# A change to a kernel

A Trainium2 kernel in Tile for eight cores. Each change is traced through the code before it is run; then its result is given, and at the end why.

## The inputs

From the reference program:

~~~python
D_MODEL = 1024
BATCH = 1
SEQ = 512
DEPTH = 2
GRID_W = 64
CTX_LEN = 256
FOUR_GROUPS = 4
FOUR_GROUP_W = D_MODEL // 16
FOUR_WIDTH = FOUR_GROUPS * FOUR_GROUP_W
RET_HEADS = 4
RET_HEAD_DIM = (3 * D_MODEL // 8) // 4
RET_WIDTH = RET_HEADS * RET_HEAD_DIM
NA_HEADS = 6
NA_HEAD_DIM = (3 * D_MODEL // 8) // 6
NA_WIDTH = NA_HEADS * NA_HEAD_DIM
PROJ_WIDTH = FOUR_WIDTH + 4 * RET_WIDTH + 3 * NA_WIDTH
SPLIT_IDX = (FOUR_WIDTH,
             FOUR_WIDTH + RET_WIDTH,
             FOUR_WIDTH + 2 * RET_WIDTH,
             FOUR_WIDTH + 3 * RET_WIDTH,
             FOUR_WIDTH + 4 * RET_WIDTH,
             FOUR_WIDTH + 4 * RET_WIDTH + NA_WIDTH,
             FOUR_WIDTH + 4 * RET_WIDTH + 2 * NA_WIDTH)
RET_CHUNK = 128
NA_WIN_ROWS = 8
NA_WIN_COLS = 16
NA_QBLOCK_COLS = 16
NA_KBLOCK_COLS = NA_QBLOCK_COLS + NA_WIN_COLS
D_FF = ((8 * D_MODEL // 3 + 255) // 256) * 256
ROPE_BASE = 10000.0
NORM_EPS = 1e-6
NEG_INF = -1e30
_drawn_inputs = setup_float32
def setup_float32(seed: int = 0) -> dict:
    key = jax.random.key(0)
    ks = jax.random.split(key, 20)
    nrm = lambda k, shape, s: jax.random.normal(k, shape, jnp.float32) * s
    gamma0 = 1.0 - 2.0 ** (-5.0 - np.arange(RET_HEADS))
    logit0 = jnp.asarray(np.log(gamma0 / (1.0 - gamma0)).astype(np.float32))
    return {
        "x": nrm(ks[0], (BATCH, SEQ, D_MODEL), 1.0),
        "c": nrm(ks[1], (BATCH, D_MODEL), 1.0),
        "ctx": nrm(ks[2], (BATCH, CTX_LEN, D_MODEL), 1.0),
        "c_ctx": nrm(ks[3], (D_MODEL,), 1.0),
        "w_ada": nrm(ks[4], (DEPTH, D_MODEL, 6 * D_MODEL), 0.5 * D_MODEL ** -0.5),
        "b_ada": nrm(ks[5], (DEPTH, 6 * D_MODEL), 0.01),
        "g_mix": 1.0 + nrm(ks[6], (DEPTH, D_MODEL), 0.05),
        "w_in": nrm(ks[7], (DEPTH, D_MODEL, PROJ_WIDTH), D_MODEL ** -0.5),
        "ret_decay_logit": logit0[None, None, :] + nrm(ks[8], (DEPTH, 2, RET_HEADS), 0.1),
        "ret_norm_g": 1.0 + nrm(ks[9], (DEPTH, RET_WIDTH), 0.05),
        "w_four": nrm(ks[10], (DEPTH, FOUR_WIDTH, FOUR_WIDTH), FOUR_WIDTH ** -0.5),
        "na_rpb": nrm(ks[11], (DEPTH, NA_HEADS, 2 * NA_WIN_ROWS - 1, 2 * NA_WIN_COLS - 1), 0.1),
        "w_out": nrm(ks[12], (DEPTH, D_MODEL, D_MODEL), D_MODEL ** -0.5),
        "g_ffn": 1.0 + nrm(ks[13], (DEPTH, D_MODEL), 0.05),
        "w1": nrm(ks[14], (DEPTH, D_MODEL, D_FF), D_MODEL ** -0.5),
        "w3": nrm(ks[15], (DEPTH, D_MODEL, D_FF), D_MODEL ** -0.5),
        "w2": nrm(ks[16], (DEPTH, D_FF, D_MODEL), D_FF ** -0.5),
        "g_final": 1.0 + nrm(ks[17], (D_MODEL,), 0.05),
    }
def setup_float32(seed=0):
    import zlib
    import numpy as np
    out = dict(_drawn_inputs(seed))
    spreads = {}
    factors = {'b_ada': 3.607, 'g_mix': 2.967, 'ret_norm_g': 6.584, 'na_rpb': 8.0, 'g_ffn': 6.245}
    for name, (base, spread) in spreads.items():
        noise = np.random.default_rng([zlib.crc32(name.encode()), seed]).standard_normal(out[name].shape)
        drawn = base * np.exp(spread * noise) if base else spread * noise
        out[name] = jnp.asarray(drawn.astype(out[name].dtype))
    for name, factor in factors.items():
        out[name] = (out[name] * factor).astype(out[name].dtype)
    return out
def setup_inputs():
    return {k: jnp.asarray(v).astype(jnp.bfloat16) for k, v in setup_float32(0).items()}
~~~

## The kernel

This version passes the check below.

~~~python
import numpy as np
import ml_dtypes
import concourse.bass as bass
from concourse import mybir
from concourse.expressions import s_assert_within, smax, smin
BF = mybir.dt.bfloat16
F32 = mybir.dt.float32
I32 = mybir.dt.int32
ACT = mybir.ActivationFunctionType
ALU = mybir.AluOpType
AX = mybir.AxisListType
G8 = [list(range(8))]
D = 1024
NEG = -1e30
EPS = 1e-6
KS = 96 ** -0.5
def input_shard_spec():
    c8 = ("core_a", "core_b", "hbm")
    return {
        "x": (None, None, c8),
        "ctx": (None, None, c8),
        "w_out": (None, None, c8),
        "w1": (None, None, c8),
        "w3": (None, None, c8),
        "w2": (None, c8, None),
        "g_mix": (None, c8),
        "g_ffn": (None, c8),
        "g_final": (c8,),
    }
def _tables():
    bf = ml_dtypes.bfloat16
    p = np.arange(128)
    ident = np.eye(128)
    tok = np.arange(512)
    nat = (tok % 8) * 64 + tok // 8
    row, col = nat // 64, nat % 64
    inv = 10000.0 ** (-np.arange(24) / 24.0)
    ar, ac = inv[:, None] * row[None], inv[:, None] * col[None]
    cos = np.zeros((128, 512)); sin = np.zeros((128, 512))
    cos[:96] = np.concatenate([np.cos(ar), np.cos(ar), np.cos(ac), np.cos(ac)])
    sin[:96] = np.concatenate([np.sin(ar), np.sin(ar), np.sin(ac), np.sin(ac)])
    perm = np.zeros((128, 128))
    for b in (0, 48):
        for i in range(24):
            perm[b + 24 + i, b + i] = -1.0
            perm[b + i, b + 24 + i] = 1.0
    w = np.arange(64)
    aw = 2 * np.pi * np.outer(w, w) / 64
    cw = np.zeros((128, 128))
    cw[:64, :64] = np.cos(aw); cw[:64, 64:] = -np.sin(aw)
    masks = []
    for j, c0 in ((0, 0), (1, 8), (3, 32)):
        cq = 16 * j + p // 8
        ws = np.clip(cq - 8, 0, 48)
        kc = c0 + np.arange(256) // 8
        masks.append((kc[None] >= ws[:, None]) & (kc[None] < ws[:, None] + 16))
    cb = np.concatenate([ident, perm, cw, cos, sin] + [np.where(m, 0.0, NEG) for m in masks], 1).astype(bf)
    nj = np.stack([nat[kb * 128 + p] for kb in range(4)], 1)
    lj = np.stack([p, p + 128], 1)
    m2 = np.stack([p < 64, p >= 64], 1)
    cf = np.concatenate([ident, nj, lj, m2], 1).astype(np.float32)
    def dft(n, pos):
        a = 2 * np.pi * ((pos[:, None] * pos[None]) % n) / n
        t = np.stack([np.cos(a), np.sin(a)], 1) / np.sqrt(n * 64.0)
        return np.ascontiguousarray(t.reshape(n // 128, 128, 2, n).transpose(1, 0, 2, 3)).astype(bf)
    return cb, cf, dft(512, nat), dft(256, np.arange(256))
def kernel(tc, ins, outs):
    nc = tc.nc
    pid = nc.partition_id()
    from contextlib import ExitStack
    es = ExitStack()
    with es:
        const = es.enter_context(tc.sbuf_pool(name="const", bufs=1))
        wp = es.enter_context(tc.sbuf_pool(name="wp", bufs=1))
        wk = es.enter_context(tc.sbuf_pool(name="wk", bufs=2))
        big = es.enter_context(tc.sbuf_pool(name="big", bufs=1))
        rxp = es.enter_context(tc.sbuf_pool(name="rxp", bufs=3))
        ps = es.enter_context(tc.psum_pool(name="ps", bufs=1))
        _body(tc, nc, ins, outs, pid, const, wp, wk, big, rxp, ps)
def _body(tc, nc, ins, outs, pid, const, wp, wk, big, rxp, ps):
    V, S, P, T = nc.vector, nc.scalar, nc.gpsimd, nc.tensor
    b4 = pid % 4
    isb = pid // 4
    bb = smax(pid, 4) - 4
    hs = bb + bb // 2
    qoff = smin(pid, 4) * 96 + isb * 1152 + hs * 64 + 256
    goff = smin(pid, 4) * 96 + bb * 64 + 1408 - isb * 1792
    qoff = s_assert_within(qoff, 256, 2048)[0]
    goff = s_assert_within(goff, 0, 1696)[0]
    hs = s_assert_within(hs, 0, 4)[0]
    cbn, cfn, dln, dcn = _tables()
    cb = const.tile([128, cbn.shape[1]], BF, name="cb")
    cf = const.tile([128, cfn.shape[1]], F32, name="cf")
    tdl = const.tile([128, 4, 2, 512], BF, name="tdl")
    tdc = const.tile([128, 2, 2, 256], BF, name="tdc")
    ident, perm, cw = cb[:, 0:128], cb[:, 128:256], cb[:, 256:384]
    cosT, sinT = cb[:, 384:896], cb[:, 896:1408]
    msk = lambda v: cb[:, 1408 + 256 * v:1664 + 256 * v]
    identf = cf[:, 0:128]
    nj = lambda kb: cf[:, 128 + kb:129 + kb]
    lj = lambda lb: cf[:, 132 + lb:133 + lb]
    hm = lambda h: cf[:, 134 + h:135 + h]
    onesb = const.tile([128, 128], BF, name="onesb")
    onesf = const.tile([128, 128], F32, name="onesf")
    V.memset(onesb[:], 1.0)
    V.memset(onesf[:], 1.0)
    prow = const.tile([14, 128], BF, name="prow")
    prow2 = const.tile([5, 128], BF, name="prow2")
    P.memset(prow2[:], 0.0)
    ld = nc.sync.dma_start
    la = nc.scalar.dma_start
    cbd = nc.inline_tensor(cbn, name="tab_cb")
    nc_cf = nc.inline_tensor(cfn, name="tab_cf")
    cv = const.tile([128, 2, 8], BF, name="cv")
    la(out=cv[:, 0, :], in_=ins["c"][0].rearrange("(p k) -> p k", k=8))
    la(out=cv[:, 1, :], in_=ins["c_ctx"][:].rearrange("(p k) -> p k", k=8))
    la(out=prow[0:12, :], in_=ins["b_ada"][:, :].rearrange("l (j n) -> (l j) n", j=6)[:, bass.ds(pid * 128, 128)])
    la(out=prow[12:14, :], in_=ins["g_mix"][:, :])
    wada = [wp.tile([128, 8, 6, 128], BF, name=f"wada{l}", tag="wada") for l in range(2)]
    def load_ada(l, j0, j1):
        src = ins["w_ada"][l].rearrange("(p k) (j n) -> p k j n", k=8, j=6)
        return [ld(out=wada[l][:, :, j, :], in_=src[:, :, j, bass.ds(pid * 128, 128)]) for j in range(j0, j1)]
    load_ada(0, 0, 2)
    xin = const.tile([128, 6, 128], BF, name="xin")
    ld(out=xin[:, 0:2, :], in_=ins["ctx"][0].rearrange("(t p) f -> p t f", p=128))
    ld(out=xin[:, 2:6, :], in_=ins["x"][0].rearrange("(t p) f -> p t f", p=128))
    csil = const.tile([128, 8, 2], BF, name="csil")
    cth = const.tile([128, 2, 8], F32, name="cth")
    S.activation(cth[:], cv[:], ACT.Tanh, scale=0.5)
    V.tensor_scalar(cth[:], cth[:], 0.5, 0.5, ALU.mult, ALU.add)
    V.tensor_tensor(csil[:], cth[:].rearrange("p v k -> p k v"), cv[:].rearrange("p v k -> p k v"), ALU.mult)
    la(out=cb[:, 0:128], in_=cbd[:, 0:128])
    la(out=cf[:, 128:], in_=nc_cf[:, 128:])
    dk = const.tile([128, 4], BF, name="dk")
    ld(out=dk[:].rearrange("p (l d) -> p l d", l=2),
       in_=ins["ret_decay_logit"][:, :, bass.ds(b4, 1)].rearrange("l d o -> o l d").broadcast_to([128, 2, 2]))
    ld(out=cf[:, 0:128], in_=nc_cf[:, 0:128])
    win = [wp.tile([128, 8, 4, 128], BF, name=f"win{l}", tag="win") for l in range(2)]
    wo = [wp.tile([128, 8, 128], BF, name=f"wo{l}") for l in range(2)]
    woh = [wp.tile([128, 2, 128], BF, name=f"woh{l}") for l in range(2)]
    wtop = [wp.tile([128, 2, 128], BF, name=f"wtop{l}") for l in range(2)]
    wf = [wp.tile([128, 2, 256], BF, name=f"wf{l}") for l in range(2)]
    w1 = [wp.tile([128, 8, 352], BF, name=f"w1{l}", tag="w1") for l in range(2)]
    w3 = [wp.tile([128, 8, 352], BF, name=f"w3{l}", tag="w3") for l in range(2)]
    w2 = [wp.tile([128, 3, 1024], BF, name=f"w2{l}", tag="w2") for l in range(2)]
    for l in range(2):
        P.memset(wo[l][64:128, 0:4, :], 0.0)
        P.memset(woh[l][:], 0.0)
    FULL, HALF = [0, 2, 3, 5], [1, 4]
    def load_win(l):
        v = ins["w_in"][l].rearrange("(k p) c -> p k c", p=128)
        r = [ld(out=win[l][:, :, j, :], in_=v[:, :, bass.ds(qoff + 384 * j, 128)]) for j in range(3)]
        return r + [ld(out=win[l][:, :, 3, :], in_=v[:, :, bass.ds(goff, 128)])]
    def load_wo(l):
        w = ins["w_out"][l]
        r = [ld(out=wo[l][0:96, 0:4, :], in_=w[256:640, :].rearrange("(h p) c -> p h c", p=96))]
        for i in range(4):
            r.append(ld(out=wo[l][0:64, 4 + i, :], in_=w[640 + 64 * FULL[i]:704 + 64 * FULL[i], :]))
        for i in range(2):
            r.append(ld(out=woh[l][0:64, i, :], in_=w[640 + 64 * HALF[i]:704 + 64 * HALF[i], :]))
        r.append(ld(out=wtop[l][:], in_=w[0:256, :].rearrange("(t p) c -> p t c", p=128)))
        r.append(ld(out=wf[l][:], in_=ins["w_four"][l].rearrange("(t p) c -> p t c", p=128)))
        return r
    erow = const.tile([128, 2, 2, 288], BF, name="erow")
    zer = const.tile([128, 288], BF, name="zer")
    P.memset(zer[:], 0.0)
    rown = nc.dram_tensor("rpbown", [2, 2, 15, 32], BF)
    rscr = [nc.dram_tensor(f"rpbscr{i}", [128, 288], BF) for i in range(4)]
    def rpb_spread():
        for i in range(4):
            ld(out=bass.AP(rscr[i], 1, [[2305, 16], [288, 8], [1, 256]]),
               in_=bass.AP(rown, i * 480 + 7 * 32, [[0, 16], [-32, 8], [1, 256]]))
    def rpb_fetch():
        for i in range(4):
            ld(out=erow[:, i // 2, i % 2, :], in_=rscr[i][:, :])
    load_win(0)
    ld(out=prow2[0:2, :], in_=ins["g_ffn"][:, :])
    ld(out=prow2[2:3, :], in_=ins["g_final"][:].unsqueeze(0))
    ld(out=prow2[3:5, 0:96], in_=ins["ret_norm_g"][:, bass.ds(b4 * 96, 96)])
    ld(out=rown[:, :, :, 31:32], in_=zer[0:60, 0:1])
    for l in range(2):
        ld(out=rown[l, :, :, 0:31], in_=ins["na_rpb"][l][bass.ds(hs, 2), :, :])
    for i in range(4):
        ld(out=rscr[i][:, :], in_=zer[:])
    rpb_spread()
    rpb_fetch()
    dep = mybir.DependencyInfo(mybir.DependencyClass.Sync, mybir.DependencyReason.DATA)
    def load_ffn(l, kk):
        v1, v3 = [ins[n][l].rearrange("(k p) c -> p k c", p=128) for n in ("w1", "w3")]
        q = [ld(out=w1[l][:, k:k + kk, :], in_=v1[:, k:k + kk, :]) for k in range(0, 8, kk)]
        q += [ld(out=w3[l][:, k:k + kk, :], in_=v3[:, k:k + kk, :]) for k in range(0, 8, kk)]
        q += [ld(out=w2[l][:, t, :], in_=ins["w2"][l][t * 128:(t + 1) * 128, :]) for t in range(2)]
        return q + [ld(out=w2[l][0:96, 2, :], in_=ins["w2"][l][256:352, :])]
    def pace(q, gate, n):
        for i, x in enumerate(q):
            tc.add_manual_dep(x.ins, (gate if i < n else q[i - n]).ins.name, dep, reason="pace")
    def late_loads(gate):
        q = [ld(out=cb[:, 128:], in_=cbd[:, 128:])]
        q.append(ld(out=tdc[:], in_=nc.inline_tensor(dcn, name="tab_dc")[:, :, :, :]))
        q += load_wo(0)
        q.append(ld(out=tdl[:], in_=nc.inline_tensor(dln, name="tab_dl")[:, :, :, :]))
        q += load_ada(0, 2, 6)
        q += load_ffn(0, 8)
        pace(q, gate, len(q))
    def paced_loads(gate):
        q = []
        hk = [slice(0, 4), slice(4, 8)]
        va = ins["w_ada"][1].rearrange("(p k) (j n) -> p k j n", k=8, j=6)
        vi = ins["w_in"][1].rearrange("(k p) c -> p k c", p=128)
        def ada_(*js):
            for j in js:
                for k in hk:
                    q.append(ld(out=wada[1][:, k, j, :], in_=va[:, k, j, bass.ds(pid * 128, 128)]))
        ada_(0, 1, 4, 5)
        for j in range(4):
            for k in hk:
                q.append(ld(out=win[1][:, k, j, :], in_=vi[:, k, bass.ds(goff if j == 3 else qoff + 384 * j, 128)]))
        ada_(2, 3)
        q.extend(load_wo(1))
        pace(q, gate, 2)
    lnk = const.tile([128, 1], F32, name="lnk")
    P.memset(lnk[:], float(np.log(KS)))
    rowp = const.tile([128, 512], F32, name="rowp")
    delta = const.tile([128, 1280], F32, name="delta")
    P.iota(rowp[:], [[1, 64], [64, 8]], base=0, channel_multiplier=0, allow_small_or_imprecise_dtypes=True)
    P.iota(delta[:, 0:896], [[1, 112], [64, 8]], base=-48, channel_multiplier=0, allow_small_or_imprecise_dtypes=True)
    P.iota(delta[:, 896:1280], [[1, 384]], base=-128, channel_multiplier=-1, allow_small_or_imprecise_dtypes=True)
    P.tensor_scalar(delta[:, 0:896], delta[:, 0:896], nj(0), None, ALU.subtract)
    Bp = [big.tile([128, 2, 3, 256], BF, name=f"Bp{l}") for l in range(2)]
    junk = const.tile([128, 1], F32, name="junk")
    def table(f, src):
        S.activation(junk[:], src, f)
    def mm(name="mm"):
        return ps.tile([128, 512], F32, name="pmm", tag="mm", bufs=3)
    def po():
        return ps.tile([128, 512], F32, name="pso", tag="o", bufs=3)
    def pt(dt=F32):
        n = 512 if dt == F32 else 1024
        return ps.tile([128, n], dt, name="pst", tag="t", bufs=2)
    mhalf = const.tile([128, 2], F32, name="mhalf")
    P.memset(mhalf[:], -0.5)
    def rsqrt(out, in_):
        P.tensor_tensor(out, in_, mhalf[:], ALU.pow)
    def rsqrt_v(out, x):
        y, a, t, m = [wk.tile([128, 2], I32 if i == 0 else F32, name=f"rq{i}", bufs=3)[:] for i in range(4)]
        V.tensor_scalar(y, x.bitcast(I32), -0.5, 1597463007.0, ALU.mult, ALU.add)
        yf = y.bitcast(F32)
        V.tensor_tensor(a, yf, yf, ALU.mult)
        V.tensor_scalar(m, yf, 0.375, None, ALU.mult)
        V.tensor_tensor(t, a, x, ALU.mult)
        V.scalar_tensor_tensor(a, t, -10.0 / 3.0, t, ALU.add, ALU.mult)
        V.scalar_tensor_tensor(out, a, 5.0, m, ALU.add, ALU.mult)
    trig = []
    def exchange(*xs):
        with tc.collective(replica_groups=G8, shared_outs=[x[1] for x in xs], sems=len(xs)) as cc:
            inc = []
            for (kind, dst, src, _), r in zip(xs, cc.sems):
                kw = {"repeat": "R p f -> S p R f"} if kind == "g" else {"rearrange": "R p S f -> S p R f"}
                inc.append(cc.remote_dma_broadcast_einops(dst, src, remote_sem=r, **kw))
                trig.append(cc.last_trigger)
            for (kind, dst, src, _), r, i in zip(xs, cc.sems, inc):
                cc.wait_inc(r, i, acquire=[dst])
        return [x[3] for x in xs]
    pp = const.tile([128, 24], F32, name="pp")
    tp = pt(BF)
    T.transpose(tp[:, 0:14], prow[:], ident[0:14, 0:14])
    V.tensor_copy(pp[:, 0:12], tp[:, 0:12])
    V.tensor_scalar(pp[:, 12:14], tp[:, 12:14], 32.0, None, ALU.mult)
    ada = [const.tile([128, 6, 2], F32, name=f"ada{l}") for l in range(2)]
    gsm = [const.tile([128, 2], F32, name=f"gsm{l}") for l in range(2)]
    gsf = [const.tile([128, 2], F32, name=f"gsf{l}") for l in range(2)]
    def do_ada(l, j0, j1):
        p = pt()
        for j in range(j0, j1):
            for k in range(8):
                T.matmul(p[:, 2 * j:2 * j + 2], lhsT=wada[l][:, k, j, :], rhs=csil[:, k, :], start=k == 0, stop=k == 7)
        for j in range(j0, j1):
            V.tensor_scalar(ada[l][:, j, :], p[:, 2 * j:2 * j + 2], pp[:, 6 * l + j:6 * l + j + 1], None, ALU.add)
        for (j, gs, gi) in ((1, gsm[l], 12 + l), (4, gsf[l], 14 + l)):
            if j0 <= j < j1:
                V.tensor_scalar(gs[:], ada[l][:, j, :], 1.0, pp[:, gi:gi + 1], ALU.add, ALU.mult)
    do_ada(0, 0, 2)
    xr = const.tile([128, 768], F32, name="xr")
    tx = pt(BF)
    for t in range(6):
        T.transpose(tx[:, t * 128:(t + 1) * 128], xin[:, t, :], ident)
    V.tensor_copy(xr[:, 0:256], tx[:, 0:256])
    for t in range(4):
        cp = V.tensor_copy if t < 2 else S.copy
        cp(xr[:, 256:768].rearrange("p (c r) -> p r c", r=8)[:, 2 * t:2 * t + 2, :],
                      tx[:, 256 + t * 128:384 + t * 128].rearrange("p (r c) -> p r c", r=2))
    CH = [(0, 1), (256, 0), (512, 0)]
    def warm(n, src=None):
        src = pays[2][:].bitcast(BF) if src is None else src
        w = pt()
        for i in range(n):
            T.matmul(w[:, 0:256], lhsT=onesb[:], rhs=src[:, 0:256], start=i == 0, stop=i == n - 1)
    def new_pay():
        return wk.tile([128, 131], F32, name="pay", bufs=3)
    last = []
    def prep_x(c, gs, sh, payf):
        c0, v = CH[c]
        x = xr[:, c0:c0 + 256]
        pay = payf[:].bitcast(BF)
        sq = wk.tile([128, 256], BF, name="sq")
        S.activation(sq[:], x, ACT.Square)
        V.tensor_scalar(pay[:, 0:256], x, gs[:, v:v + 1], None, ALU.mult)
        V.tensor_copy(pay[:, 256:258], sh)
        p = pt()
        for t in range(2):
            T.matmul(p[:, t:t + 1], lhsT=sq[:, t * 128:(t + 1) * 128], rhs=onesb[:, 0:1], start=True, stop=True)
        last.append(V.tensor_scalar(payf[:, 129:131], p[:, 0:2], D * EPS / 8, None, ALU.add))
    def xX(payf):
        rx = rxp.tile([128, 8, 131], F32, name="rx", bufs=4)
        return "g", rx[:], payf[:], rx
    def xM(c):
        rm = rxp.tile([128, 8, 384], BF, name="rm", bufs=2)
        return "g", rm[:], mixp[c][:], rm
    def xA(snd):
        rr = rxp.tile([128, 8, 256], BF, name="rr", bufs=2)
        return "a", rr[:], snd[:], rr
    def send_x(c, gs, sh):
        payf = new_pay()
        prep_x(c, gs, sh, payf)
        return exchange(xX(payf))[0]
    evac, mark, hold = [], [None], [None]
    def held(x):
        if hold[0] is not None:
            tc.add_manual_dep(x.ins, hold[0].ins.name, dep, reason="order")
        return x
    def stats(rxf, rsq=None, after=None):
        ss = wk.tile([128, 2], F32, name="ss")
        r = V.tensor_reduce(ss[:], rxf[:, :, 129:131].rearrange("p r t -> p t r"), AX.X, ALU.add)
        if after is not None:
            tc.add_manual_dep(r.ins, after.ins.name, dep, reason="order")
        rs = wk.tile([128, 2], F32, name="rs", bufs=4)
        (rsq or rsqrt)(rs[:], ss[:])
        dg = wk.tile([128, 256], F32, name="dg")
        for t in range(2):
            V.tensor_scalar(dg[:, t * 128:(t + 1) * 128], identf, rs[:, t:t + 1], None, ALU.mult)
        return rs, dg
    def spread(dg):
        p = pt()
        T.matmul(p[:, 0:256], lhsT=onesf[:], rhs=dg[:], start=True, stop=True)
        rb = wk.tile([128, 256], F32, name="rb", bufs=3)
        S.copy(rb[:], p[:, 0:256])
        return rb
    pays = [new_pay() for c in range(3)]
    for c in range(3):
        prep_x(c, gsm[0], ada[0][:, 0, :], pays[c])
    rx1 = exchange(*[xX(p) for p in pays])
    late_loads(trig[2])
    lgt = const.tile([128, 4], F32, name="lgt")
    nlg = const.tile([128, 4], F32, name="nlg")
    ksid = const.tile([128, 128], BF, name="ksid")
    tmp4 = const.tile([128, 4], F32, name="tmp4")
    lg4 = const.tile([128, 12], F32, name="lg4")
    EL = [big.tile([128, 1280 if l == 0 else 896], BF, name=f"EL{l}") for l in range(2)]
    Dx = [big.tile([128, 2, 512], BF, name=f"Dx{l}") for l in range(2)]
    def params():
        tp2 = pt(BF)
        T.transpose(tp2[:, 0:5], prow2[:], ident[0:5, 0:5])
        V.tensor_scalar(pp[:, 14:17], tp2[:, 0:3], 32.0, None, ALU.mult)
        V.tensor_scalar(pp[:, 17:19], tp2[:, 3:5], 0.5 * 96 ** 0.5, None, ALU.mult)
    def log_gamma():
        e, t, t2, q = tmp4, lg4[:, 0:4], lg4[:, 4:8], lg4[:, 8:12]
        V.tensor_scalar(e[:], dk[:], -1.0, None, ALU.mult)
        V.tensor_tensor(e[:], e[:], dk[:], ALU.min)
        S.activation(e[:], e[:], ACT.Exp)
        V.tensor_scalar(t, e[:], 2.0, None, ALU.add)
        V.reciprocal(t, t)
        V.tensor_tensor(t, t, e[:], ALU.mult)
        V.tensor_tensor(t2, t, t, ALU.mult)
        V.tensor_scalar(q, t2, 1.0 / 13, None, ALU.mult)
        for c in (11, 9, 7, 5, 3):
            V.scalar_tensor_tensor(q, q, 1.0 / c, t2, ALU.add, ALU.mult)
        V.scalar_tensor_tensor(q, q, 1.0, t, ALU.add, ALU.mult)
        V.tensor_scalar(lgt[:], dk[:], 0.0, None, ALU.min)
        V.scalar_tensor_tensor(lgt[:], q, -2.0, lgt[:], ALU.mult, ALU.add)
        V.tensor_scalar(nlg[:], lgt[:], -1.0, None, ALU.mult)
        V.tensor_scalar(ksid[:], ident, KS, None, ALU.mult)
    dsc = const.tile([2, 2, 6], F32, name="dsc")
    def decay_cols():
        for l in range(2):
            d = dsc[:, l, :]
            P.tensor_scalar(d[:, 4:5], lgt[0:2, 2 * l:2 * l + 1], identf[0:2, 0:1], None, ALU.mult)
            P.tensor_scalar(d[:, 5:6], lgt[0:2, 2 * l + 1:2 * l + 2], identf[0:2, 1:2], None, ALU.mult)
            P.tensor_tensor(d[:, 0:1], d[:, 4:5], d[:, 5:6], ALU.subtract)
            P.tensor_scalar(d[:, 1:2], d[:, 5:6], 512.0, None, ALU.mult)
            P.tensor_tensor(d[:, 2:3], d[:, 5:6], d[:, 4:5], ALU.subtract)
            P.tensor_scalar(d[:, 3:4], d[:, 4:5], 256.0, float(np.log(KS)), ALU.mult, ALU.add)
    a2s = [const.tile([128, 896], F32, name=f"da2{l}") for l in range(2)]
    def decay_ctx():
        a2 = wk.tile([128, 384], F32, name="da2", bufs=1)
        i = V.tensor_scalar(a2[:], delta[:, 896:1280], nlg[:, 1:2], None, ALU.mult)
        tc.add_manual_dep(i.ins, last[2].ins.name, dep, reason="order")
        V.scalar_tensor_tensor(a2[:], delta[:, 896:1280], lgt[:, 0:1], a2[:], ALU.mult, ALU.min)
        S.activation(EL[0][:, 896:1280], a2[:], ACT.Exp, bias=lnk[:])
        V.tensor_tensor(EL[0][:, 1024:1152], EL[0][:, 1024:1152], ksid[:], ALU.add)
    def decay_a(l):
        a2 = a2s[l]
        S.activation(a2[:], delta[:, 0:896], ACT.Copy, scale=nlg[:, 2 * l + 1:2 * l + 2])
        V.scalar_tensor_tensor(a2[:], delta[:, 0:896], lgt[:, 2 * l:2 * l + 1], a2[:], ALU.mult, ALU.min)
    def decay_b(l):
        er = wk.tile([2, 512], BF, name="de1", bufs=1)
        kk = wk.tile([2, 256], BF, name="de2", bufs=1)
        d = dsc[:, l, :]
        S.activation(er[:], rowp[0:2, :], ACT.Exp, bias=d[:, 1:2], scale=d[:, 0:1])
        S.activation(kk[:], delta[0:2, 1024:1280], ACT.Exp, bias=d[:, 3:4], scale=d[:, 2:3])
        S.activation(EL[l][:, 0:896], a2s[l][:], ACT.Exp, bias=lnk[:])
        P.tensor_tensor(EL[l][:, 384:512], EL[l][:, 384:512], ksid[:], ALU.add)
        for lb in range(2):
            p = po()
            T.matmul(p[:], lhsT=kk[:, lb * 128:(lb + 1) * 128], rhs=er[:], start=True, stop=True)
            V.tensor_copy(Dx[l][:, lb, :], p[:])
    def bias(l):
        for h in range(2):
            for v, off in ((0, 0), (1, -8), (2, -16)):
                e = erow[:, l, h, off + 16:off + 272].rearrange("p (r t) -> p t r", r=8)
                P.tensor_tensor(Bp[l][:, h, v, :].rearrange("p (t r) -> p t r", r=8), e,
                                msk(v).rearrange("p (t r) -> p t r", r=8), ALU.add)
    def fold(l):
        wft = wk.tile([128, 2, 256], BF, name="wft")
        tq = pt(BF)
        for i in range(2):
            for j in range(2):
                T.transpose(tq[:, (j * 2 + i) * 128:(j * 2 + i + 1) * 128], wf[l][:, i, j * 128:(j + 1) * 128], ident)
        V.tensor_copy(wft[:].rearrange("p j i -> p (j i)"), tq[:, 0:512])
        pf = mm()
        for g in range(4):
            for j in range(2):
                T.matmul(pf[64:128, g * 128:(g + 1) * 128], lhsT=wft[:, j, g * 64:(g + 1) * 64], rhs=wtop[l][:, j, :],
                         start=j == 0, stop=j == 1)
        V.tensor_copy(wo[l][64:128, 4:8, :].rearrange("p g c -> p (g c)"), pf[64:128, :])
    qT = big.tile([128, 768], BF, name="qT")
    kT = big.tile([128, 768], BF, name="kT")
    gT = big.tile([128, 768], BF, name="gT")
    vt = big.tile([128, 6, 130], BF, name="vt")
    P.memset(vt[:, :, 0:1], 0.0)
    P.memset(vt[:, :, 129:130], 0.0)
    mixp = [big.tile([128, 384], BF, name=f"mixp{c}") for c in range(3)]
    for c in range(3):
        P.memset(mixp[c][:], 0.0)
    bcol = [const.tile([128, 4, 2], F32, name=f"bcol{l}") for l in range(2)]
    vb = [const.tile([128, 2, 128], F32, name=f"vb{l}") for l in range(2)]
    dests = {0: qT, 1: kT, 3: gT}
    def inproj(l, c, rx, done):
        c0, v = CH[c]
        rs, dg = stats(rx, rsqrt_v if l == 0 else None, evac[-1] if l == 0 and c else None)
        rx = rx[:].bitcast(BF)
        js = [1] if (l == 1 and c == 0) else [1, 0, 3]
        pj = {}
        def group(j):
            n = 256 if j in done else 258
            p = pj[j] = mm()
            for k in range(8):
                T.matmul(p[:, 0:n], lhsT=win[l][:, k, j, :], rhs=rx[:, k, 0:n], start=k == 0, stop=k == 7)
            if j not in done:
                done.add(j)
                S.copy(bcol[l][:, j, :], p[:, 256:258])
        for j in js[:2]:
            group(j)
        rb = spread(dg)
        for j in js:
            if j not in pj:
                group(j)
            t = wk.tile([128, 256], F32, name="ipt")
            evac.append(V.tensor_tensor(t[:], pj[j][:, 0:256], rb[:], ALU.mult))
            S.activation(dests[j][:, c0:c0 + 256], t[:], ACT.Identity, bias=bcol[l][:, j, v:v + 1])
        if c == 0:
            p = mm()
            for vv in range(2):
                for k in range(8):
                    T.matmul(p[:, vv * 128:(vv + 1) * 128], lhsT=rx[:, k, 256 + vv:257 + vv].broadcast_to([128, 128]),
                             rhs=win[l][:, k, 2, :], start=k == 0, stop=k == 7)
            V.tensor_copy(vb[l][:].rearrange("p a b -> p (a b)"), p[:, 0:256])
        for t in range(2):
            p = mm()
            for k in range(8):
                T.matmul(p[:, 0:128], lhsT=rx[:, k, t * 128:(t + 1) * 128], rhs=win[l][:, k, 2, :], start=k == 0, stop=k == 7)
            mark[0] = V.scalar_tensor_tensor(vt[:, c0 // 128 + t, 1:129], p[:, 0:128], rs[:, t:t + 1], vb[l][:, v, :], ALU.mult, ALU.add)
    def rope(c):
        c0, q0 = c * 256, (c - 1) * 256
        for src, dst in ((kT, kr), (qT, qr)):
            p = po()
            held(T.matmul(p[0:96, 0:256], lhsT=perm[0:96, 0:96], rhs=src[0:96, c0:c0 + 256], start=True, stop=True))
            a = wk.tile([128, 256], BF, name="ra")
            b = wk.tile([128, 256], BF, name="rb2")
            held(V.tensor_tensor(a[0:96, :], src[0:96, c0:c0 + 256], cosT[0:96, q0:q0 + 256], ALU.mult))
            V.tensor_tensor(b[0:96, :], p[0:96, 0:256], sinT[0:96, q0:q0 + 256], ALU.mult)
            V.tensor_tensor(dst[0:96, q0:q0 + 256], a[0:96, :], b[0:96, :], ALU.add)
    qr = big.tile([128, 512], BF, name="qr")
    kr = big.tile([128, 512], BF, name="kr")
    def mixtiles():
        return {"W": wk.tile([128, 1536], BF, name="mW"), "sg": wk.tile([128, 256], BF, name="sg", bufs=3),
                "sm": wk.tile([128, 4], F32, name="msm", bufs=3), "on": wk.tile([128, 192], BF, name="mon", bufs=3)}
    def ret1(l, c, X):
        c0 = c * 256
        W = X["W"][:].rearrange("p (k f) -> p k f", f=256)
        if c:
            u = slice((c - 1) * 256, c * 256)
            keys = [(kT[0:96, lb * 128:(lb + 1) * 128], Dx[l][:, lb, u], lb) for lb in range(2)]
            keys += [(kr[0:96, kb * 128:(kb + 1) * 128], EL[l][:, 384 - 128 * kb + (c - 1) * 256:640 - 128 * kb + (c - 1) * 256], 2 + kb) for kb in range(4)]
            qq = qr[0:96, u]
        else:
            keys = [(kT[0:96, lb * 128:(lb + 1) * 128], EL[l][:, 1024 - 128 * lb:1280 - 128 * lb], lb) for lb in range(2)]
            qq = qT[0:96, 0:256]
        th = wk.tile([128, 256], BF, name="sgt")
        held(S.activation(th[0:96, :], gT[0:96, c0:c0 + 256], ACT.Tanh, scale=0.5))
        for n in range(0, len(keys), 2):
            p = po()
            i = keys[n][2]
            for m in range(2):
                held(T.matmul(p[:, m * 256:(m + 1) * 256], lhsT=keys[n + m][0], rhs=qq, start=True, stop=True))
            for m in range(2):
                V.tensor_tensor(W[:, i + m, :], p[:, m * 256:(m + 1) * 256], keys[n + m][1], ALU.mult)
        V.scalar_tensor_tensor(X["sg"][0:96, :], th[0:96, :], 1.0, gT[0:96, c0:c0 + 256], ALU.add, ALU.mult)
    def ret2(l, c, X):
        W = X["W"][:].rearrange("p (k f) -> p k f", f=256)
        nk = 6 if c else 2
        ss, rs = X["sm"][:, 0:2], X["sm"][:, 2:4]
        o = po()
        for t in range(2):
            for i in range(nk):
                T.matmul(o[:, t * 96:(t + 1) * 96], lhsT=W[:, i, t * 128:(t + 1) * 128], rhs=vt[:, i, 1:97],
                         start=i == 0, stop=i == nk - 1)
            j = wk.tile([128, 96], BF, name="rjunk")
            S.activation(j[:], o[:, t * 96:(t + 1) * 96], ACT.Square, accum_out=ss[:, t:t + 1])
        (V if c else P).tensor_scalar(ss, ss, 96 * EPS, None, ALU.add)
        (rsqrt_v if c else rsqrt)(rs, ss)
        for t in range(2):
            S.activation(X["on"][:, t * 96:(t + 1) * 96], o[:, t * 96:(t + 1) * 96], ACT.Copy, scale=rs[:, t:t + 1])
    def ret3(l, c, X):
        tq = pt(BF)
        for t in range(2):
            T.transpose(tq[0:96, t * 128:(t + 1) * 128], X["on"][:, t * 96:(t + 1) * 96], ident)
        V.scalar_tensor_tensor(mixp[c][0:96, 0:256], tq[0:96, 0:256],
                               pp[0:96, 17 + l:18 + l], X["sg"][0:96, :], ALU.mult, ALU.mult)
    PC = {0: [(2, 0, 128, 0), (3, 0, 128, 128)], 1: [(3, 0, 128, 64), (2, 64, 128, 0), (4, 0, 64, 192)],
          2: [(4, 0, 128, 64), (3, 64, 128, 0), (5, 0, 64, 192)], 3: [(4, 0, 128, 0), (5, 0, 128, 128)]}
    WS = {0: 0, 1: 64, 2: 192, 3: 256}
    qz = big.tile([128, 2, 768], BF, name="qz")
    def qsplit(c):
        for h in range(2):
            held(V.tensor_scalar(qz[:, h, c * 256:(c + 1) * 256], qT[:, c * 256:(c + 1) * 256], hm(h), 0.125, ALU.mult, ALU.mult))
    vx = big.tile([128, 2, 130], BF, name="vx")
    def vmix():
        for b in range(2):
            P.tensor_copy(vx[64:128, b, :], vt[64:128, 2 + b, :])
            P.tensor_copy(vx[0:64, b, :], vt[0:64, 4 + b, :])
    def units(c, par):
        return [(u, h, jj, 2 * (c - 1) + jj) for u, (h, jj) in enumerate(((par, 0), (par, 1), (1 - par, par)))]
    def pcs(c, j):
        if not c:
            return [(lb, 0, 128, lb * 128) for lb in range(2)]
        r = list(PC[j])
        r[1:1] = [(lb, 0, 128, 256 + lb * 128) for lb in range(2)]
        return r
    def na1(l, c, par, X):
        n = 256 if c else 0
        for u, h, jj, j in units(c, par):
            q = qz[:, h, c * 256 + jj * 128:c * 256 + (jj + 1) * 128]
            p = po()
            if c:
                var = {0: 0, 1: 1, 2: 1, 3: 2}[j]
                T.matmul(p[:, 0:256], lhsT=q, rhs=kT[:, 256 + WS[j]:512 + WS[j]], start=True, stop=False)
                T.matmul(p[:, 0:256], lhsT=ident, rhs=Bp[l][:, h, var, :], start=False, stop=True)
            T.matmul(p[:, n:n + 256], lhsT=q, rhs=kT[:, 0:256], start=True, stop=True)
            m = wk.tile([128, 1], F32, name="nm", bufs=3)
            V.tensor_reduce(m[:], p[:, 0:n + 256], AX.X, ALU.max, negate=True)
            S.activation(X["W"][:, u * 512:u * 512 + n + 256], p[:, 0:n + 256], ACT.Exp, bias=m[:], accum_out=X["sm"][:, u:u + 1])
    def na2(l, c, par, X, mid=()):
        n = 256 if c else 0
        o = po()
        rc = wk.tile([128, 4], F32, name="nrc")
        for u, h, jj, j in units(c, par):
            pieces = pcs(c, j)
            tq = pt(BF)
            for i, (vi, r0, r1, w) in enumerate(pieces):
                i = min(i, 3)
                T.transpose(tq[r0:r1, i * 128:(i + 1) * 128], X["W"][:, u * 512 + w:u * 512 + w + r1 - r0], ident)
            pT = wk.tile([128, 512], BF, name="npT", bufs=3)
            cp = S.copy if u == 1 else V.tensor_copy
            cp(pT[:, 0:n + 256], tq[:, 0:n + 256])
            vo = 1 + 64 * h
            if u < len(mid):
                mid[u]()
            np_ = min(len(pieces), 4)
            for i in range(np_):
                vv = vx[:, j - 1, vo:vo + 64] if pieces[i][1] else vt[:, pieces[i][0], vo:vo + 64]
                T.matmul(o[:, u * 64:(u + 1) * 64], lhsT=pT[:, i * 128:(i + 1) * 128], rhs=vv, start=i == 0, stop=i == np_ - 1)
            V.reciprocal(rc[:, u:u + 1], X["sm"][:, u:u + 1])
            V.tensor_scalar(X["on"][:, u * 64:(u + 1) * 64], o[:, u * 64:(u + 1) * 64], rc[:, u:u + 1], None, ALU.mult)
    def na3(l, c, par, X):
        tq = pt(BF)
        for u in range(3):
            T.transpose(tq[0:64, u * 128:(u + 1) * 128], X["on"][:, u * 64:(u + 1) * 64], ident)
        S.copy(mixp[c][0:64, 0:384], tq[0:64, 0:384])
    xc = big.tile([128, 6, 128], BF, name="xc")
    def four_a(c):
        p = po()
        for t in range(2):
            held(T.matmul(p[:, t * 128:(t + 1) * 128], lhsT=gT[:, c * 256 + t * 128:c * 256 + (t + 1) * 128], rhs=cw, start=True, stop=True))
        V.tensor_copy(xc[:, 2 * c:2 * c + 2, :].rearrange("p t f -> p (t f)"), p[:, 0:256])
    def four_b(c):
        for f in four_parts(c, 1):
            f()
    def four_parts(c, n):
        o = []
        ts = [(t, s) for t in range(4 if c else 2) for s in range(2)]
        def part(i):
            if i == 0:
                o.append(po())
            m = len(ts) // n
            for t, s in ts[i * m:(i + 1) * m]:
                tab = tdl[:, t, s, (c - 1) * 256:c * 256] if c else tdc[:, t, s, :]
                T.matmul(o[0][64:128, 0:256], lhsT=xc[:, (2 if c else 0) + t, s * 64:(s + 1) * 64], rhs=tab,
                         start=(t, s) == ts[0], stop=(t, s) == ts[-1])
            if i == n - 1:
                S.copy(mixp[c][64:128, 0:256], o[0][64:128, 0:256])
        return [lambda i=i: part(i) for i in range(n)]
    def arms(fa, fb):
        with tc.If(pid < 4) as cmp:
            fa()
        with cmp.Else():
            with tc.If(pid % 2 < 1) as cmp2:
                fb(0)
            with cmp2.Else():
                fb(1)
    def outproj(l, c, rm, payf):
        c0, v = CH[c]
        p = mm()
        for k in range(8):
            T.matmul(p[:, 0:256], lhsT=wo[l][:, k, :], rhs=rm[:, k, 0:256], start=k == 0, stop=False)
        for h in range(2):
            for par in range(2):
                T.matmul(p[:, par * 128:(par + 1) * 128], lhsT=woh[l][:, h, :], rhs=rm[:, 4 + 2 * h + par, 256:384],
                         start=False, stop=h == 1 and par == 1)
        x = xr[:, c0:c0 + 256]
        V.scalar_tensor_tensor(x, p[:, 0:256], ada[l][:, 2, v:v + 1], x, ALU.mult, ALU.add)
        prep_x(c, gsf[l], ada[l][:, 3, :], payf)
    fb = [const.tile([128, 6, 2], F32, name=f"fb{l}") for l in range(2)]
    MT = [(0, 128), (128, 128), (256, 96)]
    def up(l, c, rx, first, act):
        c0, v = CH[c]
        rs, dg = stats(rx)
        rx = rx[:].bitcast(BF)
        n = 258 if first else 256
        rb = None
        for m, (f0, fw) in enumerate(MT):
            pr = []
            for i, w in enumerate((w1[l], w3[l])):
                p = mm()
                for k in range(8):
                    T.matmul(p[0:fw, 0:n], lhsT=w[:, k, f0:f0 + fw], rhs=rx[:, k, 0:n], start=k == 0, stop=k == 7)
                if first:
                    S.copy(fb[l][0:fw, m * 2 + i, :], p[0:fw, 256:258])
                pr.append(p)
            rb = rb or spread(dg)
            t1 = wk.tile([128, 256], F32, name="t1")
            t3 = wk.tile([128, 256], F32, name="t3")
            s1 = wk.tile([128, 256], F32, name="s1")
            V.tensor_tensor(t1[0:fw, :], pr[0][0:fw, 0:256], rb[0:fw, :], ALU.mult)
            S.activation(s1[0:fw, :], t1[0:fw, :], ACT.Silu, bias=fb[l][0:fw, m * 2, v:v + 1])
            V.tensor_tensor(t3[0:fw, :], pr[1][0:fw, 0:256], rb[0:fw, :], ALU.mult)
            V.scalar_tensor_tensor(act[0:fw, m, :], t3[0:fw, :], fb[l][0:fw, m * 2 + 1, v:v + 1], s1[0:fw, :], ALU.add, ALU.mult)
    def down(l, act, snd):
        for s in range(0, 8, 2):
            p = mm()
            for e in range(2):
                for m, (f0, fw) in enumerate(MT):
                    T.matmul(p[:, e * 256:(e + 1) * 256], lhsT=w2[l][0:fw, m, (s + e) * 128:(s + e + 1) * 128],
                             rhs=act[0:fw, m, :], start=m == 0, stop=m == 2)
            S.copy(snd[:, s:s + 2, :].rearrange("p s f -> p (s f)"), p[:])
    def ffn_reduce(l, c, rr):
        c0, v = CH[c]
        p = mm()
        for k in range(8):
            T.matmul(p[:, 0:256], lhsT=ident, rhs=rr[:, k, :], start=k == 0, stop=k == 7)
        x = xr[:, c0:c0 + 256]
        V.scalar_tensor_tensor(x, p[:, 0:256], ada[l][:, 5, v:v + 1], x, ALU.mult, ALU.add)
    def final(c):
        c0, v = CH[c]
        x = xr[:, c0:c0 + 256]
        payf = new_pay()
        pay = payf[:].bitcast(BF)
        sq = wk.tile([128, 256], BF, name="sq")
        xg = wk.tile([128, 256], BF, name="xg")
        S.activation(sq[:], x, ACT.Square)
        V.tensor_scalar(xg[:], x, pp[:, 16:17], None, ALU.mult)
        p = pt()
        for t in range(2):
            T.matmul(p[:, t:t + 1], lhsT=sq[:, t * 128:(t + 1) * 128], rhs=onesb[:, 0:1], start=True, stop=True)
        V.tensor_scalar(payf[:, 128:130], p[:, 0:2], D * EPS / 8, None, ALU.add)
        tq = pt(BF)
        for t in range(2):
            T.transpose(tq[:, t * 128:(t + 1) * 128], xg[:, t * 128:(t + 1) * 128], ident)
        V.tensor_copy(pay[:, 0:256], tq[:, 0:256])
        rff = rxp.tile([128, 8, 131], F32, name="rx", bufs=4)
        exchange(("g", rff[:, :, 0:130], payf[:, 0:130], None))
        rf = rff[:].bitcast(BF)
        ss = wk.tile([128, 2], F32, name="ss")
        V.tensor_reduce(ss[:], rff[:, :, 128:130].rearrange("p r t -> p t r"), AX.X, ALU.add)
        rs = wk.tile([128, 2], F32, name="rs", bufs=4)
        rsqrt(rs[:], ss[:])
        ov = outs[0][0].rearrange("(r c) f -> c r f", r=8)
        for t in range(2):
            y = wk.tile([128, 1024], BF, name="y")
            src = rf[:, :, t * 128:(t + 1) * 128]
            V.tensor_scalar(y[:].rearrange("p (r f) -> p r f", r=8), src, rs[:, t:t + 1], None, ALU.mult)
            cc = (c0 - 256 + t * 128) // 8
            nc.sync.dma_start(out=ov[cc:cc + 16, :, :], in_=y[:])
    new_snd = lambda: wk.tile([128, 8, 256], BF, name="snd")
    new_act = lambda: wk.tile([128, 3, 256], BF, name="act")
    done = set()
    log_gamma()
    decay_cols()
    warm(20)
    with tc.If(pid < 4):
        decay_ctx()
        decay_a(0)
        decay_b(0)
    inproj(0, 0, rx1[0], done)
    inproj(0, 1, rx1[1], done)
    with tc.If(pid > 3):
        bias(0)
    inproj(0, 2, rx1[2], done)
    params()
    hold[0] = mark[0]
    X0, X1 = mixtiles(), mixtiles()
    def stage(*fs):
        def fa():
            for k, l, c, X in fs:
                {1: ret1, 2: ret2, 3: ret3}[k](l, c, X)
        def fb(par):
            for k, l, c, X in fs:
                {1: na1, 2: na2, 3: na3}[k](l, c, par, X)
        return fa, fb
    def phase(fs, ea=None, eb=None, pa=None, pb=None):
        fa, fb = stage(*fs)
        def a():
            if pa:
                pa()
            fa()
            if ea:
                ea()
        def b(par):
            if pb:
                pb()
            fb(par)
            if eb:
                eb()
        arms(a, b)
    X2 = mixtiles()
    def mix0_a():
        ret1(0, 0, X0)
        rope(1)
        ret2(0, 0, X0)
        rope(2)
        ret1(0, 1, X1)
        ret3(0, 0, X0)
    def mix0_b(par):
        qsplit(0)
        na1(0, 0, par, X0)
        four_a(0)
        qsplit(1)
        vmix()
        bias(1)
        na2(0, 0, par, X0, four_parts(0, 2))
        na3(0, 0, par, X0)
        na1(0, 1, par, X1)
    def mix1_a():
        ret2(0, 1, X1)
        ret3(0, 1, X1)
    def mix1_b(par):
        four_a(1)
        four_a(2)
        na2(0, 1, par, X1, four_parts(1, 2))
        na3(0, 1, par, X1)
    def mix2_a():
        ret1(0, 2, X2)
        ret2(0, 2, X2)
        ret3(0, 2, X2)
        decay_a(1)
        decay_b(1)
    def mix2_b(par):
        qsplit(2)
        na1(0, 2, par, X2)
        na2(0, 2, par, X2, four_parts(2, 2))
        na3(0, 2, par, X2)
    arms(mix0_a, mix0_b)
    hold[0] = None
    (rm0,) = exchange(xM(0))
    fold(0)
    do_ada(0, 2, 6)
    arms(mix1_a, mix1_b)
    (rm1,) = exchange(xM(1))
    pay0, pay1 = new_pay(), new_pay()
    outproj(0, 0, rm0, pay0)
    rx3 = {}
    (rx3[0],) = exchange(xX(pay0))
    paced_loads(trig[-1])
    arms(mix2_a, mix2_b)
    (rm2,) = exchange(xM(2))
    act0, snd0 = new_act(), new_snd()
    table(ACT.Silu, mixp[1][:, 0:1])
    up(0, 0, rx3[0], True, act0)
    outproj(0, 1, rm1, pay1)
    (rx3[1],) = exchange(xX(pay1))
    down(0, act0, snd0)
    (rr0,) = exchange(xA(snd0))
    pay2, payn = new_pay(), new_pay()
    outproj(0, 2, rm2, pay2)
    (rx3[2],) = exchange(xX(pay2))
    act1, snd1 = new_act(), new_snd()
    up(0, 1, rx3[1], False, act1)
    do_ada(1, 0, 2)
    do_ada(1, 4, 6)
    ffn_reduce(0, 0, rr0)
    prep_x(0, gsm[1], ada[1][:, 0, :], payn)
    down(0, act1, snd1)
    rx1 = {}
    rx1[0], rr1 = exchange(xX(payn), xA(snd1))
    act2, snd2 = new_act(), new_snd()
    up(0, 2, rx3[2], False, act2)
    ffn_reduce(0, 1, rr1)
    pay1 = new_pay()
    prep_x(1, gsm[1], ada[1][:, 0, :], pay1)
    down(0, act2, snd2)
    rx1[1], rr2 = exchange(xX(pay1), xA(snd2))
    done = set()
    inproj(1, 0, rx1[0], done)
    do_ada(1, 2, 4)
    fold(1)
    table(ACT.Exp, vb[1][:, 0, 0:1])
    ffn_reduce(0, 2, rr2)
    rx1[2] = send_x(2, gsm[1], ada[1][:, 0, :])
    pace(load_ffn(1, 4), trig[-1], 2)
    inproj(1, 1, rx1[1], done)
    arms(lambda: rope(1), lambda par: (qsplit(1), four_a(1)))
    inproj(1, 2, rx1[2], done)
    X1, X2 = mixtiles(), mixtiles()
    def mix_a():
        rope(2)
        ret1(1, 1, X1)
        ret2(1, 1, X1)
        ret1(1, 2, X2)
        ret3(1, 1, X1)
    def mix_b(par):
        na1(1, 1, par, X1)
        qsplit(2)
        vmix()
        four_a(2)
        na2(1, 1, par, X1, four_parts(1, 2))
        na3(1, 1, par, X1)
        na1(1, 2, par, X2)
    arms(mix_a, mix_b)
    (rm1,) = exchange(xM(1))
    phase([(2, 1, 2, X2)], eb=lambda: four_b(2))
    phase([(3, 1, 2, X2)])
    (rm2,) = exchange(xM(2))
    table(ACT.Silu, mixp[2][:, 0:1])
    pay1, pay2 = new_pay(), new_pay()
    outproj(1, 1, rm1, pay1)
    (rx3[1],) = exchange(xX(pay1))
    warm(8, pay1[:].bitcast(BF))
    outproj(1, 2, rm2, pay2)
    (rx3[2],) = exchange(xX(pay2))
    act1, act2, snd1, snd2 = new_act(), new_act(), new_snd(), new_snd()
    up(1, 1, rx3[1], True, act1)
    down(1, act1, snd1)
    (rr1,) = exchange(xA(snd1))
    up(1, 2, rx3[2], False, act2)
    ffn_reduce(1, 1, rr1)
    final(1)
    down(1, act2, snd2)
    (rr2,) = exchange(xA(snd2))
    ffn_reduce(1, 2, rr2)
    final(2)
~~~

## The check

Each version is built for the chip and then run in the instruction-level simulator with its race detector on. The run must end, and the outputs must be finite and agree with the reference within bounds. A version can fail by a data race, a semaphore race, a deadlock, NaN or inf, wrong values, a read of memory that it has not written, or a refusal by the build. The simulator fills memory that was never written with NaN and refuses most reads of bytes that still belong to an earlier tile. Tile gives a tile its slot at its first write; tiles of one tag take their slots in the order in which the code first writes them, while other ready work may be reordered; a deadlock over slots is found when the kernel is built.

## Change 1, to the kernel above

~~~diff
--- before.py
+++ after.py
@@ -200,7 +200,6 @@
         q += load_wo(0)
         q.append(ld(out=tdl[:], in_=nc.inline_tensor(dln, name="tab_dl")[:, :, :, :]))
         q += load_ada(0, 2, 6)
-        q += load_ffn(0, 8)
         pace(q, gate, len(q))
     def paced_loads(gate):
         q = []
@@ -408,7 +407,7 @@
         S.activation(er[:], rowp[0:2, :], ACT.Exp, bias=d[:, 1:2], scale=d[:, 0:1])
         S.activation(kk[:], delta[0:2, 1024:1280], ACT.Exp, bias=d[:, 3:4], scale=d[:, 2:3])
         S.activation(EL[l][:, 0:896], a2s[l][:], ACT.Exp, bias=lnk[:])
-        P.tensor_tensor(EL[l][:, 384:512], EL[l][:, 384:512], ksid[:], ALU.add)
+        (V if l else P).tensor_tensor(EL[l][:, 384:512], EL[l][:, 384:512], ksid[:], ALU.add)
         for lb in range(2):
             p = po()
             T.matmul(p[:], lhsT=kk[:, lb * 128:(lb + 1) * 128], rhs=er[:], start=True, stop=True)
@@ -754,10 +753,8 @@
     X2 = mixtiles()
     def mix0_a():
         ret1(0, 0, X0)
+        ret2(0, 0, X0)
         rope(1)
-        ret2(0, 0, X0)
-        rope(2)
-        ret1(0, 1, X1)
         ret3(0, 0, X0)
     def mix0_b(par):
         qsplit(0)
@@ -770,8 +767,11 @@
         na3(0, 0, par, X0)
         na1(0, 1, par, X1)
     def mix1_a():
+        ret1(0, 1, X1)
         ret2(0, 1, X1)
+        rope(2)
         ret3(0, 1, X1)
+        decay_a(1)
     def mix1_b(par):
         four_a(1)
         four_a(2)
@@ -781,7 +781,6 @@
         ret1(0, 2, X2)
         ret2(0, 2, X2)
         ret3(0, 2, X2)
-        decay_a(1)
         decay_b(1)
     def mix2_b(par):
         qsplit(2)
@@ -791,6 +790,7 @@
     arms(mix0_a, mix0_b)
     hold[0] = None
     (rm0,) = exchange(xM(0))
+    pace(load_ffn(0, 4), trig[-1], 2)
     fold(0)
     do_ada(0, 2, 6)
     arms(mix1_a, mix1_b)
@@ -803,7 +803,7 @@
     arms(mix2_a, mix2_b)
     (rm2,) = exchange(xM(2))
     act0, snd0 = new_act(), new_snd()
-    table(ACT.Silu, mixp[1][:, 0:1])
+    table(ACT.Silu, mixp[2][:, 0:1])
     up(0, 0, rx3[0], True, act0)
     outproj(0, 1, rm1, pay1)
     (rx3[1],) = exchange(xX(pay1))
~~~

### Trace

1. The hunks in order.
 - `late_loads` drops `load_ffn(0, 8)`, the writer of `w1[0]`, `w3[0]`, `w2[0]`.
 - `decay_b` moves the `EL[l][:, 384:512]` add to VectorE for l=1.
 - `mix0_a` is now ret1(0,0), ret2(0,0), rope(1), ret3(0,0). It loses rope(2) and ret1(0,1,X1).
 - `mix1_a` gains ret1(0,1,X1) first, rope(2) after ret2, and decay_a(1) last (`a2s[1]`).
 - `mix2_a` loses decay_a(1).
 - `pace(load_ffn(0, 4), trig[-1], 2)` appears after `exchange(xM(0))`.
 - `table(ACT.Silu, ...)` now reads `mixp[2]`.

2. Is any byte of `w1[0]`, `w3[0]` or `w2[0]` read before the new load writes it? The first reader is `up(0, 0, ...)`, well after the new call in program order, and `down` comes later still. With kk=4 the list holds 2 + 2 + 2 + 1 = 7 DMAs. Items 0 and 1 hang on `trig[-1]`, the trigger of the xM(0) exchange; items 2 to 6 hang on q[0] to q[4]. The k ranges 0:4 and 4:8 cover all eight, and `w2` gets rows 0:128, 128:256 and 256:352. The edges run backward only, so there is no cycle. Layer 1's `load_ffn(1, 4)` uses the same tags later and still follows the layer-0 readers.

3. Is the VectorE add legal? `EL[1]` and `ksid` are both BF in SBUF at partition 0. The slice 384:512 lies inside 896 columns, and `ksid` is written in `log_gamma()`. The exp that fills `EL[1]` precedes the add in `decay_b`. Tile orders ACT to VectorE by the tile accesses, so this is closed.

4. decay_a(1) reads `delta` and `nlg`/`lgt`, all written before the mixing, and writes `a2s[1]`, a tile of its own in `const`. Its reader, decay_b(1), is in `mix2_a`, later. Both run only under pid < 4, so producer and consumer share the arm. `table` on `mixp[2][:, 0:1]` reads a column that the memset wrote over the whole tile, then mix2 overwrote.

5. `mix0_a`: does ret2(0,0) before rope(1) lack anything? With c=0, ret2 reads `X0["W"]` blocks 0 and 1, written by ret1(0,0), and `vt` tiles 0 and 1, written by inproj(0,0). Neither depends on rope. ret3(0,0) reads `X0["on"]` and `sg`, both filled. The "o" tag rotates over 3 slots with tiles that are each consumed at once: one pair in ret1, one `o` in ret2, two in rope(1).

6. Now the moved ret1(0,1,X1). Its keys for c=1 are `kT[0:96, lb*128:...]` for lb 0 and 1, then `kr[0:96, kb * 128:(kb + 1) * 128]` for kb 0 to 3. That reads `kr` columns 0:512. Its query is `qr[0:96, 0:256]`. Who has written these? rope(c) writes `dst[0:96, q0:q0 + 256]` with q0 = (c - 1) * 256. rope(1), in `mix0_a`, writes `kr` and `qr` columns 0:256. rope(2) writes columns 256:512.

7. In the new `mix1_a` the order is `ret1(0, 1, X1)`, `ret2(0, 1, X1)`, `rope(2)`. Run the loop of ret1: n=0 takes lb 0 and 1 from `kT`; n=2 takes kb 0 and 1, `kr` columns 0:256, written. n=4 takes kb 2 and 3, `kr` columns 256:512, with no writer earlier in the program. Could another line have filled them? `kr = big.tile([128, 512], BF, name="kr")` is followed by no memset (the memsets cover `vt`, `mixp`, `zer` and others), and only rope names `kr` as a destination. This is layer 0, so no earlier layer left data. Nor can scheduling help: read before write in program order makes rope(2) wait for ret1's read, never the reverse.

8. What follows: the matmul streams 128-column lhsT slices of unwritten bytes, NaN in the simulator. `W[:, 4]` and `W[:, 5]` become NaN, ret2(0,1) sums all six blocks with nk=6, and `mixp[1]` then spreads through `exchange(xM(1))`.

9. Is rope(2) still in time elsewhere? ret1(0,2) in `mix2_a` reads `qr` 256:512 and all of `kr` after it. In layer 1, mix_a calls rope(2) before ret1(1,1). Only the one place is broken.

10. Weighing: no ordering, slot or legality fault showed in the other hunks. The read of `kr` columns 256:512 by ret1(0,1,X1) ahead of rope(2) is certain on every schedule, on the cores with pid < 4. The first thing met should be that read of never-written SBUF; NaN in later tensors is its consequence. The forecast is a failure by an unwritten read.

Verdict before the run: it reads memory that it has not written, or goes out of bounds (chance of passing: 3 in 100).

### Result

The version read memory that it had not written, or went out of bounds.

~~~text
concourse.bass_interp.WorkerFailure: Worker process crashed during simulation: 1 (exit code 1), 2 (exit code 1), 3 (exit code 1), 4 (exit code 1)
Worker 1 raised RuntimeError: Attempt to read data for sbuf tensor kr_338 (id: 87) accessed memory that's uninitialized
(The other workers' errors are in this exception's `raised`, and on stderr.)
~~~

## Why change 1 failed

Another version passed the same check. Against the failing version:

~~~diff
--- before.py
+++ after.py
@@ -767,9 +767,9 @@
         na3(0, 0, par, X0)
         na1(0, 1, par, X1)
     def mix1_a():
+        rope(2)
         ret1(0, 1, X1)
         ret2(0, 1, X1)
-        rope(2)
         ret3(0, 1, X1)
         decay_a(1)
     def mix1_b(par):
~~~

The message names `kr_338`: a read of uninitialised SBUF. In the failing `mix1_a` the order is `ret1(0, 1, X1)`, `ret2(0, 1, X1)`, `rope(2)`.

`ret1` with c=1 takes keys `kr[0:96, kb * 128:(kb + 1) * 128]` for kb 0 to 3, so columns 0:512. `rope(c)` writes `dst[0:96, q0:q0 + 256]` with q0 = (c - 1) * 256. `rope(1)`, left in `mix0_a`, fills 0:256, and 256:512 is filled only by `rope(2)`. No memset covers `kr`. The pass at n=4 therefore uses columns 256:384 and 384:512 as `lhsT` before any write, likely the matmul that the simulator refused. The code runs this arm for `pid < 4`, which fits four failed workers.

The deciding rule comes from the code (which lines write `kr`) and from the checker's refusal of unwritten reads. In the first passing kernel `mix0_a` ran both `rope(1)` and `rope(2)` before `ret1(0, 1, X1)`.

The repair's hunk puts `rope(2)` ahead of `ret1(0, 1, X1)`, so the columns hold rotated keys before the read: a cure. On a chip (not run) the code would multiply whatever SBUF held there and sum it through `ret2`, so the result would be harmed too.

The trace in hindsight. The forecast was right, by the right cause: steps 6 and 7 decided it, setting `kr` columns 0:512 read against 0:256 written.

Step 8 is false in two places. "the matmul streams 128-column lhsT slices" is wrong: by the Trainium skill's TensorE page `lhsT` is the stationary operand, loaded rather than streamed. "`W[:, 4]` and `W[:, 5]` become NaN" did not happen in this run: the simulator stopped at the read of `kr`. Step 10's "NaN in later tensors is its consequence" falls with it. Step 4's "then mix2 overwrote" is too wide for `pid < 4`: there `ret3` writes only `mixp[c][0:96, 0:256]`, so partitions 96:128 of the column that `table` reads still hold the memset's zeros; they are written, so the step's conclusion stands.

The recounts hold: 7 DMAs, blocks 4 and 5, nk=6. The result settles the `kr` read. The later version's pass raises no objection in simulation to the other hunks; the chip is not run.

To carry over. When a call that fills part of a tile is moved between stages, list the column ranges that each reader takes and check that every one is written earlier in program order; here c=1 of `ret1` needs the keys of both `rope` calls.
